# RMS-norm reciprocal root moved from ScalarE to VectorE, with regrouped early up-projection and low-rank matmuls and new adaLN pacing

A Trainium2 kernel in Tile, reviewed for correctness before it was run.

## The reference

~~~python
import jax
import jax.numpy as jnp
from jax import lax
import numpy as np
D_MODEL = 1024
BATCH = 1
SEQ = 256
DEPTH = 2
GRID_W = 64
CTX_LEN = 256
M_HEADS = 4
M_HEAD_DIM = 256
M_WIDTH = M_HEADS * M_HEAD_DIM
M_CHUNK = 64
M_CONV = 3
A_HEADS = 8
A_NOPE = 128
A_ROPE = 64
A_VDIM = 128
A_QRANK = 384
A_KVRANK = 256
A_QBLOCK = 128
AXIS_ROT = A_ROPE // 2
ROPE_THETA = 10000.0
D_FF = 2816
N_BRANCH = 2
N_MOD = 9
EPS = 1e-6
IN_GROUPS = (('m_q', M_WIDTH), ('m_k', M_WIDTH), ('m_v', M_WIDTH), ('m_o', M_WIDTH), ('m_gate', 4 * M_HEADS), ('a_cq', A_QRANK), ('a_ckv', A_KVRANK), ('a_kr', A_ROPE), ('br_gate', N_BRANCH * D_MODEL))
IN_WIDTH = 4 * M_WIDTH + 4 * M_HEADS + A_QRANK + A_KVRANK + A_ROPE + N_BRANCH * D_MODEL
ALL_GROUPS = ('m_q', 'm_k', 'm_v', 'm_o', 'm_gate', 'a_cq', 'a_ckv', 'a_kr', 'br_gate')
CTX_KV_GROUPS = ('m_k', 'm_v', 'm_gate', 'a_ckv', 'a_kr')
kernel_name = 'hybrid_mlstm_mla_macaron_dit'
def _rmsnorm(x, g):
    xf = x.astype(jnp.float32)
    y = xf * lax.rsqrt(jnp.mean(xf * xf, axis=-1, keepdims=True) + EPS)
    return (y * g.astype(jnp.float32)).astype(x.dtype)
def _modulate(h, shift, scale):
    return h * (1 + scale) + shift
def _swiglu(h, w_up, w_dn):
    a, b = jnp.split(h @ w_up, 2, axis=-1)
    return (jax.nn.silu(a) * b) @ w_dn
def _short_conv(x, w):
    pad = M_CONV // 2
    T = x.shape[1]
    xp = jnp.pad(x, ((0, 0), (pad, pad), (0, 0)))
    return sum(xp[:, i:i + T] * w[i] for i in range(M_CONV))
def _project(h, w_in, names):
    sizes = dict(IN_GROUPS)
    offs, o = {}, 0
    for name, n in IN_GROUPS:
        offs[name] = o
        o += n
    w = w_in if names == ALL_GROUPS else jnp.concatenate([w_in[:, offs[k]:offs[k] + sizes[k]] for k in names], axis=1)
    z = h @ w
    cuts = np.cumsum([sizes[k] for k in names])[:-1].tolist()
    return dict(zip(names, jnp.split(z, cuts, axis=-1)))
def _rope_tables(row, col):
    inv = ROPE_THETA ** (-jnp.arange(0, AXIS_ROT, 2, dtype=jnp.float32) / AXIS_ROT)
    ang = jnp.concatenate([row[:, None] * inv, col[:, None] * inv], axis=-1)
    return jnp.cos(ang), jnp.sin(ang)
def _rope(x, cos, sin):
    xr = x.astype(jnp.float32).reshape(*x.shape[:-1], A_ROPE // 2, 2)
    x1, x2 = xr[..., 0], xr[..., 1]
    c, s = cos[:, None, :], sin[:, None, :]
    out = jnp.stack([x1 * c - x2 * s, x1 * s + x2 * c], axis=-1)
    return out.reshape(x.shape).astype(x.dtype)
def _mlstm_kvg(z, p):
    B, T = z['m_k'].shape[:2]
    k = jax.nn.silu(_short_conv(z['m_k'], p['w_conv'][:, M_WIDTH:])).reshape(B, T, M_HEADS, M_HEAD_DIM)
    v = z['m_v'].reshape(B, T, M_HEADS, M_HEAD_DIM)
    g = (z['m_gate'] + p['b_gate']).reshape(B, T, 2, 2, M_HEADS)
    return k, v, g
def _mlstm_q(z, p):
    B, T = z['m_q'].shape[:2]
    q = jax.nn.silu(_short_conv(z['m_q'], p['w_conv'][:, :M_WIDTH])) * (M_HEAD_DIM ** -0.5)
    return q.reshape(B, T, M_HEADS, M_HEAD_DIM)
def _mlstm_scan(k, v, ig, fg, state, q=None):
    B, T, H, dh = k.shape
    nc = T // M_CHUNK
    def chunks(a):
        a = a.astype(jnp.float32).reshape(B, nc, M_CHUNK, H, *a.shape[3:])
        return jnp.moveaxis(a, (1, 3), (0, 2))
    xs = (chunks(k), chunks(v), chunks(ig), chunks(jax.nn.log_sigmoid(fg.astype(jnp.float32))))
    if q is not None:
        xs = xs + (chunks(q),)
    tri = jnp.tril(jnp.ones((M_CHUNK, M_CHUNK), dtype=bool))
    def body(carry, xc):
        C, n, m = carry
        kc, vc, ic, lc = xc[:4]
        b = jnp.cumsum(lc, axis=-1)
        bL = b[..., -1]
        end_log = bL[..., None] - b + ic
        m_new = jnp.maximum(bL + m, jnp.max(end_log, axis=-1))
        a_state = jnp.exp(bL + m - m_new)
        w_end = jnp.exp(end_log - m_new[..., None])
        C_new = a_state[..., None, None] * C + jnp.einsum('bhs,bhsk,bhsv->bhkv', w_end, kc, vc)
        n_new = a_state[..., None] * n + jnp.einsum('bhs,bhsk->bhk', w_end, kc)
        new = (C_new, n_new, m_new)
        if q is None:
            return new, None
        qc = xc[4]
        dlog = jnp.where(tri, b[..., :, None] - b[..., None, :] + ic[..., None, :], -jnp.inf)
        inter = b + m[..., None]
        mj = jnp.maximum(inter, jnp.max(dlog, axis=-1))
        s = jnp.einsum('bhjd,bhsd->bhjs', qc, kc) * jnp.exp(dlog - mj[..., None])
        e_inter = jnp.exp(inter - mj)
        num = s @ vc + e_inter[..., None] * (qc @ C)
        den = jnp.sum(s, axis=-1) + e_inter * jnp.einsum('bhjk,bhk->bhj', qc, n)
        h = num / jnp.maximum(jnp.abs(den), jnp.exp(-mj))[..., None]
        return new, h
    state, hs = lax.scan(body, state, xs)
    if q is None:
        return state, None
    return state, jnp.moveaxis(hs, (0, 2), (1, 3)).reshape(B, T, H, dh)
def _identity(a):
    return a
def _flip(a):
    return a[:, ::-1]
def _mlstm_out(h, z, p):
    B, T = h.shape[:2]
    hn = _rmsnorm(h, p['g_mh'].reshape(M_HEADS, M_HEAD_DIM)).astype(z['m_o'].dtype).reshape(B, T, M_WIDTH)
    return jax.nn.sigmoid(z['m_o']) * hn
def _mla_kv(z, p, cos, sin):
    B, T = z['a_ckv'].shape[:2]
    kv = (_rmsnorm(z['a_ckv'], p['g_kva']) @ p['w_ukv']).reshape(B, T, A_HEADS, A_NOPE + A_VDIM)
    k_nope, v = kv[..., :A_NOPE], kv[..., A_NOPE:]
    k_rope = z['a_kr'][:, :, None, :]
    if cos is not None:
        k_rope = _rope(k_rope, cos, sin)
    k = jnp.concatenate([k_nope, jnp.broadcast_to(k_rope, (B, T, A_HEADS, A_ROPE))], axis=-1)
    return k, v
def _mla_q(z, p, cos, sin):
    B, T = z['a_cq'].shape[:2]
    q = (_rmsnorm(z['a_cq'], p['g_qa']) @ p['w_uq']).reshape(B, T, A_HEADS, A_NOPE + A_ROPE)
    q_nope, q_rope = q[..., :A_NOPE], q[..., A_NOPE:]
    if cos is not None:
        q_rope = _rope(q_rope, cos, sin)
    return jnp.concatenate([q_nope, q_rope], axis=-1)
def _attend(q, k, v):
    B, T, H, dqk = q.shape
    blk = min(A_QBLOCK, T)
    nb = T // blk
    scale = dqk ** -0.5
    qb = jnp.moveaxis(q.reshape(B, nb, blk, H, dqk), 1, 0)
    def one(qi):
        s = jnp.einsum('bqhd,bkhd->bhqk', qi, k).astype(jnp.float32) * scale
        pr = jax.nn.softmax(s, axis=-1).astype(v.dtype)
        return jnp.einsum('bhqk,bkhd->bqhd', pr, v)
    o = lax.map(one, qb)
    return jnp.moveaxis(o, 0, 1).reshape(B, T, H * v.shape[-1])
def _merge(hm, ha, z, p):
    g_m, g_a = jnp.split(jax.nn.sigmoid(z['br_gate']), N_BRANCH, axis=-1)
    return (g_m * (hm @ p['w_bm']) + g_a * (ha @ p['w_ba'])) @ p['w_out']
def _token_mix(hc, hx, p, cos, sin, ctx_out):
    zc = _project(hc, p['w_in'], ALL_GROUPS if ctx_out else CTX_KV_GROUPS)
    zx = _project(hx, p['w_in'], ALL_GROUPS)
    B = hx.shape[0]
    kc, vc, gc = _mlstm_kvg(zc, p)
    kx, vx, gx = _mlstm_kvg(zx, p)
    qc = _mlstm_q(zc, p) if ctx_out else None
    qx = _mlstm_q(zx, p)
    state0 = (jnp.zeros((B, M_HEADS, M_HEAD_DIM, M_HEAD_DIM), jnp.float32), jnp.zeros((B, M_HEADS, M_HEAD_DIM), jnp.float32), jnp.zeros((B, M_HEADS), jnp.float32))
    h_ctx, h_lat = 0.0, 0.0
    for d in range(2):
        f = _identity if d == 0 else _flip
        st_c, hcd = _mlstm_scan(f(kc), f(vc), f(gc[:, :, d, 0]), f(gc[:, :, d, 1]), state0, None if qc is None else f(qc))
        _, hxd = _mlstm_scan(f(kx), f(vx), f(gx[:, :, d, 0]), f(gx[:, :, d, 1]), st_c, f(qx))
        h_lat = h_lat + f(hxd)
        if ctx_out:
            h_ctx = h_ctx + f(hcd)
    k_c, v_c = _mla_kv(zc, p, None, None)
    k_x, v_x = _mla_kv(zx, p, cos, sin)
    a_lat = _attend(_mla_q(zx, p, cos, sin), jnp.concatenate([k_c, k_x], axis=1), jnp.concatenate([v_c, v_x], axis=1))
    y_lat = _merge(_mlstm_out(h_lat, zx, p), a_lat, zx, p)
    if not ctx_out:
        return None, y_lat
    a_ctx = _attend(_mla_q(zc, p, None, None), k_c, v_c)
    y_ctx = _merge(_mlstm_out(h_ctx, zc, p), a_ctx, zc, p)
    return y_ctx, y_lat
def setup_inputs(seed: int = 0) -> dict:
    key = jax.random.key(seed)
    ks = jax.random.split(key, 32)
    L, D = DEPTH, D_MODEL
    def nrm(k, shape, s):
        return s * jax.random.normal(k, shape, jnp.float32)
    def gain(k, shape):
        return 1.0 + 0.05 * jax.random.normal(k, shape, jnp.float32)
    ib = nrm(ks[20], (L, 2, M_HEADS), 0.1)
    fb = 3.0 + 3.0 * jax.random.uniform(ks[21], (L, 2, M_HEADS), jnp.float32)
    b_gate = jnp.stack([ib, fb], axis=2).reshape(L, 4 * M_HEADS)
    return {
        'x': nrm(ks[0], (BATCH, SEQ, D), 1.0),
        'c': nrm(ks[1], (BATCH, D), 1.0),
        'ctx': nrm(ks[2], (BATCH, CTX_LEN, D), 1.0),
        'c_ctx': nrm(ks[3], (D,), 1.0),
        'w_ada': nrm(ks[4], (L, D, N_MOD * D), 0.5 * D ** -0.5),
        'b_ada': nrm(ks[5], (L, N_MOD * D), 0.02),
        'g_n1': gain(ks[6], (L, D)),
        'g_n2': gain(ks[7], (L, D)),
        'g_n3': gain(ks[8], (L, D)),
        'w_ff1_up': nrm(ks[9], (L, D, 2 * D_FF), D ** -0.5),
        'w_ff1_dn': nrm(ks[10], (L, D_FF, D), D_FF ** -0.5),
        'w_ff2_up': nrm(ks[11], (L, D, 2 * D_FF), D ** -0.5),
        'w_ff2_dn': nrm(ks[12], (L, D_FF, D), D_FF ** -0.5),
        'w_in': nrm(ks[13], (L, D, IN_WIDTH), D ** -0.5),
        'b_gate': b_gate,
        'w_conv': nrm(ks[14], (L, M_CONV, 2 * M_WIDTH), M_CONV ** -0.5),
        'g_mh': gain(ks[15], (L, M_WIDTH)),
        'g_qa': gain(ks[16], (L, A_QRANK)),
        'g_kva': gain(ks[17], (L, A_KVRANK)),
        'w_uq': nrm(ks[18], (L, A_QRANK, A_HEADS * (A_NOPE + A_ROPE)), A_QRANK ** -0.5),
        'w_ukv': nrm(ks[19], (L, A_KVRANK, A_HEADS * (A_NOPE + A_VDIM)), A_KVRANK ** -0.5),
        'w_bm': nrm(ks[22], (L, M_WIDTH, D), M_WIDTH ** -0.5),
        'w_ba': nrm(ks[23], (L, A_HEADS * A_VDIM, D), (A_HEADS * A_VDIM) ** -0.5),
        'w_out': nrm(ks[24], (L, D, D), D ** -0.5),
        'g_final': gain(ks[25], (D,)),
    }
def reference(x, c, ctx, c_ctx, w_ada, b_ada, g_n1, g_n2, g_n3, w_ff1_up, w_ff1_dn, w_ff2_up, w_ff2_dn, w_in, b_gate, w_conv, g_mh, g_qa, g_kva, w_uq, w_ukv, w_bm, w_ba, w_out, g_final):
    S = x.shape[1]
    ROWS = S // GRID_W
    row = jnp.repeat(jnp.arange(ROWS, dtype=jnp.float32), GRID_W)
    col = jnp.tile(jnp.arange(GRID_W, dtype=jnp.float32), ROWS)
    cos, sin = _rope_tables(row, col)
    for l in range(DEPTH):
        last = l == DEPTH - 1
        p = {'w_in': w_in[l], 'b_gate': b_gate[l], 'w_conv': w_conv[l], 'g_mh': g_mh[l], 'g_qa': g_qa[l], 'g_kva': g_kva[l], 'w_uq': w_uq[l], 'w_ukv': w_ukv[l], 'w_bm': w_bm[l], 'w_ba': w_ba[l], 'w_out': w_out[l]}
        mx = [m[:, None, :] for m in jnp.split(jax.nn.silu(c) @ w_ada[l] + b_ada[l], N_MOD, axis=-1)]
        mc = jnp.split(jax.nn.silu(c_ctx) @ w_ada[l] + b_ada[l], N_MOD, axis=-1)
        x = x + 0.5 * mx[2] * _swiglu(_modulate(_rmsnorm(x, g_n1[l]), mx[0], mx[1]), w_ff1_up[l], w_ff1_dn[l])
        ctx = ctx + 0.5 * mc[2] * _swiglu(_modulate(_rmsnorm(ctx, g_n1[l]), mc[0], mc[1]), w_ff1_up[l], w_ff1_dn[l])
        y_ctx, y_lat = _token_mix(_modulate(_rmsnorm(ctx, g_n2[l]), mc[3], mc[4]), _modulate(_rmsnorm(x, g_n2[l]), mx[3], mx[4]), p, cos, sin, not last)
        x = x + mx[5] * y_lat
        x = x + 0.5 * mx[8] * _swiglu(_modulate(_rmsnorm(x, g_n3[l]), mx[6], mx[7]), w_ff2_up[l], w_ff2_dn[l])
        if not last:
            ctx = ctx + mc[5] * y_ctx
            ctx = ctx + 0.5 * mc[8] * _swiglu(_modulate(_rmsnorm(ctx, g_n3[l]), mc[6], mc[7]), w_ff2_up[l], w_ff2_dn[l])
    return _rmsnorm(x, g_final)
_drawn_inputs = setup_inputs
def setup_inputs(seed=0):
    import zlib
    import numpy as np
    out = dict(_drawn_inputs(seed))
    spreads = {}
    factors = {'g_n1': 5.148,
     'g_n2': 8.0,
     'g_n3': 5.458,
     'g_mh': 8.0,
     'g_qa': 8.0,
     'g_kva': 8.0,
     'w_uq': 2.687}
    for name, (base, spread) in spreads.items():
        noise = np.random.default_rng([zlib.crc32(name.encode()), seed]).standard_normal(out[name].shape)
        drawn = base * np.exp(spread * noise) if base else spread * noise
        out[name] = jnp.asarray(drawn.astype(out[name].dtype))
    for name, factor in factors.items():
        out[name] = (out[name] * factor).astype(out[name].dtype)
    return out
~~~

## The kernel before

This version passed the check below.

Parts that the change does not touch are left out, as marked.

~~~python
from itertools import chain, groupby
from contextlib import ExitStack, nullcontext
import numpy as np
import concourse.bass as bass
from concourse import mybir
F32 = mybir.dt.float32
F32R = mybir.dt.float32r
I32 = mybir.dt.int32
AF = mybir.ActivationFunctionType
ALU = mybir.AluOpType
AX = mybir.AxisListType
PSUM = bass.MemoryType.PSUM
P = 128
D = 1024
KB = D // P
T = 512
HALF = 256
DEPTH = 2
NH = 4
HD = 256
AH = 8
NOPE = 128
ROPE = 64
QR = 384
KVR = 256
DFF = 2816
FB = DFF // P
CH = FB // 2
NMOD = 9
EPS = 1e-6
GRID_W = 64
THETA = 10000.0
UW = 1024
CTX = slice(0, HALF)
LAT = slice(HALF, T)
MAGIC = 3072.0
RSQRT_BITS = float(0x5F3759DF)
AHEAD = 150
AHEAD_S = 110
SEVEN = ((0, 1), (1, 0))
FIRST = 4
STEPS = (FB - FIRST) // 2
CHUNKS = ((4, 1), (0, 4), (0, 4))
WB = 4
STB = 6
FEED = ((2, 10.5), (5, 10))
SLOW = (3, 2)
EARLY = 2
SOON = 40
BEFORE = {5: 1, 7: 1, 3: 1, 1: 6, 4: 6, 2: 7, 6: 7}
TAIL = 3
START = ((4, 4), (4, 4))
MARKS = (7, 7, 7, 7, 7, 7)
BEHIND = {5: 2, 7: 10}
PLAIN = (0, 0, 0, 1, 1, 1, 1, 0)
ROOM = (((1, 2, 2), (2, 4, 4), (3, 4, 4), (4, 4, 6), (4, 4, 8)), ((2, 4, 4), (2, 4, 8), (3, 4, 8), (4, 4, 8), (4, 4, 8)))
GATES = [32 * d + 64 * k + h for d in range(2) for k in range(2) for h in range(4)]
SEL = [0, 1, 2, 3, 32, 33, 34, 35]
def _columns():
    cols, n = {}, 0
    def add(key, width):
        nonlocal n
        cols[key] = n
# ... lines 64 to 75 left out
COLS, NCOL = _columns()
def _unit_index():
    idx, n = {}, 0
    for l in range(DEPTH):
        for ff in range(2):
# ... lines 81 to 102 left out
            if (l, ff) in SEVEN:
# ... lines 104 to 107 left out
                for t in range(STEPS):
                    for q in ("a11", "a12", "a21", "a22"):
                        idx[("up7", l, ff, t, q)] = n
                        n += 1
                for c in range(len(CHUNKS)):
                    for nb in range(KB):
                        idx[("dn7", l, ff, c, nb)] = n
# ... lines 115 to 126 left out
UNITS, NUNIT = _unit_index()
ADA = {g: 8 * i for i, g in enumerate([(0, g) for g in range(2, NMOD)] + [(1, g) for g in range(NMOD)])}
DN_SPLIT = ((0, 6), (6, CH))
def body(ctx, tc, A):
# ... lines 131 to 134 left out
    cp = ctx.enter_context(tc.tile_pool(name="const", bufs=1))
    wp = ctx.enter_context(tc.tile_pool(name="wp", bufs=3))
    ap_ = ctx.enter_context(tc.tile_pool(name="ap", bufs=54))
    sp = ctx.enter_context(tc.tile_pool(name="sp", bufs=4))
    pp = ctx.enter_context(tc.tile_pool(name="pp", bufs=8, space=PSUM))
    V, S, G, TE = nc.vector, nc.scalar, nc.gpsimd, nc.tensor
    def act(dt=F32, name="a"):
        return ap_.tile([P, 516], dt, tag="act", name=name)
    def psum(name="ps"):
        return pp.tile([P, 512], F32, tag="ps", name=name)
    hh = cp.tile([P, KB, T], F32R, name="hh")
    hl = cp.tile([P, KB, T], F32R, name="hl")
    vecs = cp.tile([P, NCOL], F32, name="vecs")
    consts = cp.tile([P, 2 * P + 2 * HALF], F32, name="consts")
    nc.sync.dma_start(vecs, vecs_d)
    xs = [act(F32, "x")[:, :T] for _ in range(KB)]
    for j in range(KB):
        nc.sync.dma_start(xs[j], xT[:, j, :])
    dp = ctx.enter_context(tc.tile_pool(name="dram", bufs=1, space=bass.MemoryType.DRAM))
    aside = dp.tile([P, KB, T], F32, name="aside")
    def put_aside():
        for j in range(KB):
            nc.sync.dma_start(aside[:, j, :], xs[j])
    def bring_back():
        for j in range(KB):
            xs[j] = act(F32, "x")[:, :T]
            nc.sync.dma_start(xs[j], aside[:, j, :])
    nc.sync.dma_start(consts, consts_d)
    ident = consts[:, 0:P]
    swap = consts[:, P : 2 * P]
    ones = cp.tile([P, P], F32, name="ones")
    G.memset(ones, 1.0)
    cosT = consts[:, 2 * P : 2 * P + HALF]
    sinT = consts[:, 2 * P + HALF :]
    epsc = cp.tile([P, 1], F32, name="epsc")
    G.memset(epsc, EPS)
    sel_s = cp.tile([100, 8], F32, name="sel_s")
    sel = cp.tile([100, 8], F32R, name="sel")
    spread = cp.tile([P, P], F32, name="spread")
    zo = cp.tile([P, 2, 4], F32, name="zo")
    G.memset(zo, 0.0)
    G.memset(zo[:, :, 0:1], 1.0)
    gmh = cp.tile([P, DEPTH, KB], F32, name="gmh")
    for l in range(DEPTH):
        c = COLS["g_mh", l]
        V.tensor_scalar(gmh[:, l, :], vecs[:, c : c + KB], 0.5, None, ALU.mult)
    def vcol(key, i=0):
        c = COLS[key] + i
        return vecs[:, c : c + 1]
    def pair(n):
        if n <= HALF:
            t = act(F32R, "hl")
            return t[:, :n], t[:, HALF : HALF + n]
        return act(F32R, "hi")[:, :n], act(F32R, "lo")[:, :n]
    def split(src, n, hi_lo=None, scale=None):
        hi, lo = pair(n) if hi_lo is None else hi_lo
        if scale is None:
            S.activation(hi, src, AF.Copy)
            V.tensor_tensor(lo, src, hi.bitcast(F32), ALU.subtract)
        else:
            S.activation(hi, src, AF.Copy, scale=scale)
            V.scalar_tensor_tensor(lo, src, scale, hi.bitcast(F32), ALU.mult, ALU.subtract)
        return hi, lo
    ahead = [1]
    behind = []
    gates = []
    def load(dst, src):
        with tc.issue_after(behind.pop(0)) if behind else nullcontext():
            nc.sync.dma_start(dst, src)
    def unit(key, n, kb):
        with tc.high_priority(offset=ahead[0]):
            st = wp.tile([P, UW], F32, tag="st", name="st", bufs=STB)
            load(st[:, :n], wall[UNITS[key], :, :n])
            hi = wp.tile([P, UW], F32R, tag="wh", name="wh", bufs=WB)
            lo = wp.tile([P, UW], F32R, tag="wl", name="wl", bufs=WB)
# ... lines 210 to 216 left out
    def units(keys, n, kb):
# ... lines 218 to 222 left out
        return res
    def mm3(ps, lhs, rhs, lsl=slice(None), rsl=slice(None), late=False):
        n = len(lhs)
        steps = [(k, *p) for k in range(n) for p in ((0, 0), (1, 0), (0, 1))]
        if late:
            steps.sort(key=lambda t: t[2])
        for i, (k, a, b) in enumerate(steps):
            TE.matmul(ps, lhs[k][a][:, lsl], rhs[k][b][:, rsl], start=i == 0, stop=i == 3 * n - 1)
    def mmu(parts, keys, n, kb, rhs, flip=False, turns=True):
        k0, nk = 0, len(rhs)
        for key in keys:
# ... lines 234 to 251 left out
            k0 += kb
    def run(gen):
        for _ in gen:
            pass
    held = [None]
    def need_ln():
        if held[0] != "ln":
            held[0] = "ln"
            held[1:] = [tc.keep_in_program_order(S.preload_act_table_set("natural_log_exp_and_others"))]
    def ln(out, src, **kw):
        need_ln()
        with tc.issue_after(held[1].ins):
# ... lines 264 to 271 left out
    mhalf = cp.tile([P, 2, 72], F32, name="mhalf")
    for l in range(DEPTH):
        for s in range(2):
            mods[l, s] = cp.tile([P, 72], F32, name=f"mod{l}{s}")
# ... lines 276 to 284 left out
    def ada_first():
        scp = cp.tile([P, KB, 4], F32R, name="scp")
        sc3 = sc.rearrange("p (k s) -> p k s", s=2)
        split(sc3, 16, (scp[:, :, 0:2], scp[:, :, 2:4]))
        bias = cp.tile([P, 16], F32, name="bias")
# ... lines 290 to 328 left out
    def ada_block(cb, l, g, j, sts):
        t = g * 8 + j
        streams = streams_of(l, g)
        for q, st in enumerate(sts):
            for s in streams:
                o = st if s == streams[-1] else act(F32, "junk")[:, :512]
                dst = mhalf[:, s, t : t + 1] if q else mods[l, s][:, t : t + 1]
                V.scalar_tensor_tensor(o, st, 0.5, cb[s, q], ALU.mult, ALU.mult, accum_out=dst)
    def ada_group_end(l, g):
        streams = streams_of(l, g)
# ... lines 339 to 348 left out
    class Ada:
        def __init__(self, l, groups, ahead):
            self.todo = [(l, g, j) for g in groups for j in range(8)]
            self.n, self.done, self.loaded, self.ahead = len(self.todo), 0, [], ahead
            self.cb = None
        def load(self, upto):
            while len(self.loaded) < min(upto, self.n):
                self.loaded.append(ada_load(*self.todo[len(self.loaded)]))
        def begin(self):
            l, g, _ = self.todo[0]
            self.cb = silu_rows(streams_of(l, g))
        def run(self, frac):
            if self.cb is None:
                self.begin()
            while self.done < min(self.n, round(frac * self.n)):
                self.load(self.done + self.ahead)
                l, g, j = self.todo[self.done]
                ada_block(self.cb, l, g, j, self.loaded[self.done])
                if j == 7:
                    ada_group_end(l, g)
                self.done += 1
            self.load(self.done + self.ahead)
    def mod(l, s, g, j):
        return mods[l, s][:, g * 8 + j : g * 8 + j + 1]
    def newton(r, ss, n, width, t=None):
        t = act(F32, "nw")[:, :n] if t is None else t
        V.scalar_tensor_tensor(t, ss, width * EPS, r, ALU.add, ALU.mult)
        V.scalar_tensor_tensor(t, t, -0.5 / width, r, ALU.mult, ALU.mult)
        V.scalar_tensor_tensor(r, t, 1.5, r, ALU.add, ALU.mult)
    def rstd_of(sq_sum, n, width):
        ps = psum("nps")
        parts = sq_sum if isinstance(sq_sum, list) else [sq_sum]
        for i, t in enumerate(parts):
            TE.matmul(ps[:, :n], ones, t, start=i == 0, stop=i + 1 == len(parts))
        r = act(F32, "rstd")[:, :n]
        ln(r, ps[:, :n], bias=epsc, scale=1.0 / width)
        S.activation(r, r, AF.Exp, scale=-0.5)
        newton(r, ps[:, :n], n, width)
        return r
    class Norm:
        def __init__(self, cols):
            self.cols, self.sums = cols, []
        def add(self, j):
            sq = act(F32, "sq")[:, :HALF]
            S.activation(sq, xs[j][:, self.cols], AF.Square)
            if not self.sums or j == KB - 1:
                self.sums.append(sq)
            else:
                V.tensor_tensor(self.sums[0], self.sums[0], sq, ALU.add)
        def rstd(self):
            return rstd_of(self.sums, HALF, D)
    def norm_apply(nm, l, s, g, r=None):
        r = nm.rstd() if r is None else r
        marks = []
        for j in range(KB):
            t = act(F32, "nt")[:, :HALF]
            mark = V.scalar_tensor_tensor(t, xs[j][:, nm.cols], mod(l, s, g + 1, j), r, ALU.mult, ALU.mult)
            hi, sh = hh[:, j, nm.cols], mod(l, s, g, j)
            mark2 = S.activation(hi, t, AF.Identity, bias=sh)
            V.scalar_tensor_tensor(hl[:, j, nm.cols], t, sh, hi.bitcast(F32), ALU.add, ALU.subtract)
            marks.append((mark2.ins, mark.ins))
# ... lines 410 to 412 left out
    pending = []
    def flush():
        while pending:
            pending.pop()()
    def residual(ps, pcols, nb, l, s, g):
        cols = (CTX, LAT)[s]
        V.scalar_tensor_tensor(xs[nb][:, cols], ps[:, pcols], mod(l, s, g, nb), xs[nb][:, cols], ALU.mult, ALU.add)
    def mm_streams(ps, lhs, rhs, ks, start, stop):
        todo = [(k, a, b, s) for k in ks for a, b in ((0, 0), (1, 0), (0, 1)) for s in (0, 1)]
        for i, (k, a, b, s) in enumerate(todo):
            TE.matmul(
                ps[:, s * HALF : (s + 1) * HALF], lhs[k][a], rhs[k][s][b],
                start=start and i == 0, stop=stop and i + 1 == len(todo), skip_group_check=True,
            )
    def last_blocks(make, rhs, streams, l, g, norms, norm, tail=2):
        n = T if len(streams) == 2 else HALF
        c0 = 0 if len(streams) == 2 else HALF
        whole = KB if norms is None else KB - tail
        if norms is not None:
            need_ln()
        split_rhs = isinstance(rhs[0], dict)
        opened = {}
        if split_rhs:
            ks = range(len(rhs))
            for nb in range(2):
                opened[nb] = psum("dn"), make(nb)
                mm_streams(*opened[nb], rhs, ks[:-2], True, False)
        for nb in range(whole):
            if nb in opened:
                ps, lhs = opened[nb]
                mm_streams(ps, lhs, rhs, ks[-2:], False, True)
            elif split_rhs:
                lhs = make(nb)
                ps = psum("dn")
                mm_streams(ps, lhs, rhs, ks, True, True)
            else:
                lhs = make(nb)
                ps = psum("dn")
                mm3(ps[:, :n], lhs, rhs)
            for s in streams:
                residual(ps, slice(s * HALF - c0, (s + 1) * HALF - c0), nb, l, s, g)
                if norms is not None:
                    norms[s].add(nb)
        lhs = [make(nb) for nb in range(whole, KB)]
        for s in reversed(streams):
            for i, nb in enumerate(range(whole, KB)):
                ps = psum("dn")
                if split_rhs:
                    mm3(ps[:, :HALF], lhs[i], [r[s] for r in rhs])
                else:
                    mm3(ps[:, :HALF], lhs[i], rhs, rsl=slice(s * HALF - c0, (s + 1) * HALF - c0))
                if s == 0 and i == 0:
                    norm(1)
                residual(ps, slice(0, HALF), nb, l, s, g)
                norms[s].add(nb)
        if norms is not None:
            s = streams[0]
            if s == 0:
                pending.append(lambda: norm(0))
            else:
                norm(1)
    def gated(pa, pb, w, dst):
        t = act(F32, "sg")[:, :w]
        silu2(t, pa[:, :w])
        V.scalar_tensor_tensor(t, t, 0.5, pb[:, :w], ALU.mult, ALU.mult)
        gh, gl = dst
        S.activation(gh, t, AF.Copy)
        V.tensor_tensor(gl, t, gh.bitcast(F32), ALU.subtract)
    def up(part, keys, dst):
        w = part.stop - part.start
        pa, pb = psum("pa"), psum("pb")
        run(mmu([(pa[:, :w], slice(0, P), True), (pb[:, :w], slice(P, 2 * P), True)], keys, UW, 4, hpairs(part), turns=False))
        gated(pa, pb, w, dst)
    def up_early(part, jobs):
        w, hp = part.stop - part.start, hpairs(part)
        banks = [(psum("pa"), psum("pb")) for _ in jobs]
        for b in (0, 1):
            for (lhs, _), pair_ in zip(jobs, banks):
                for i, ps in enumerate(pair_):
                    sl = slice(i * P, (i + 1) * P)
                    for k in range(KB):
                        for a in (0, 1) if b == 0 else (0,):
                            TE.matmul(
                                ps[:, :w], lhs[k][a][:, sl], hp[k][b],
                                start=b + k + a == 0, stop=b == 1 and k == KB - 1, skip_group_check=True,
                            )
                    flush()
        for (_, dst), (pa, pb) in zip(jobs, banks):
            gated(pa, pb, w, dst)
    def ff(l, f, streams, queue, after):
        g0 = 0 if f == 0 else 6
        cols = slice(0, T) if len(streams) == 2 else LAT
        n = T if len(streams) == 2 else HALF
        step = [0.0]
        def drip(w):
            step[0] += w
            if queue:
                queue.run(min(1.0, step[0] / (CH - 1 if queue.n == KB else 2 * CH + 0.7 * (2 * KB - 3))))
        def at(dst, part):
            return [d[:, part.start - cols.start : part.stop - cols.start] for d in dst]
        for c in range(2):
            blocks = range(c * CH, (c + 1) * CH)
            keys = {i: [("up", l, f, i, u) for u in range(2)] for i in blocks}
            gs = [pair(n) for _ in blocks]
            early = []
            if c == 0:
                for i in blocks[:2]:
                    early.append((i, units(keys[i], UW, 4)))
                    if ahead[0] > 1:
                        ahead[0] = EARLY
                for part in (LAT, CTX) if len(streams) == 2 else (LAT,):
                    up_early(part, [(lhs, at(gs[i], part)) for i, lhs in early])
                drip(2.0)
            for i in blocks[len(early) :]:
                up(cols, keys[i], at(gs[i - c * CH], cols))
                drip(1.0)
                ahead[0] = AHEAD
            def make(nb, c=c):
                r = []
                for u, (a, b) in enumerate(DN_SPLIT):
                    r += units([("dn", l, f, c, nb, u)], (b - a) * P, b - a)
                drip(0.7)
                return r
            norms = {s: Norm((CTX, LAT)[s]) for s in streams} if c else None
            last_blocks(make, gs, streams, l, g0 + 2, norms, lambda s: after(norms[s], s))
        if queue:
            queue.run(1.0)
    hx, snaps, waiting = {}, {}, []
    def settle(after=None):
        while waiting:
            waiting.pop(0)(after)
    def shifted(nm, l, s, g):
        r = nm.rstd()
        h = {}
        for a in range(2):
            for q in range(2):
                h[a, q] = t = act(F32, "h7")[:, :T].rearrange("p (k t) -> p k t", k=2)
                j0 = 4 * a + 2 * q
                for i in range(2):
                    j = j0 + i
                    V.scalar_tensor_tensor(t[:, i], xs[j][:, nm.cols], mod(l, s, g + 1, j), r, ALU.mult, ALU.mult)
                    hi, sh = hh[:, j, nm.cols], mod(l, s, g, j)
                    S.activation(hi, t[:, i], AF.Identity, bias=sh)
                    V.scalar_tensor_tensor(hl[:, j, nm.cols], t[:, i], sh, hi.bitcast(F32), ALU.add, ALU.subtract)
        for (a, q), t in h.items():
# ... lines 558 to 566 left out
    def differences():
        L, C = hx.pop(1), hx.pop(0)
# ... lines 569 to 590 left out
    class Step:
# ... lines 592 to 597 left out
        def fresh(self, n, q):
            self.st[n] = wp.tile([P, UW], F32, tag="st", name="st", bufs=STB)
# ... lines 600 to 604 left out
        def weights(self, r):
            with tc.high_priority(offset=AHEAD_S):
# ... lines 607 to 622 left out
                hi = wp.tile([P, UW], F32R, tag="wh", name="wh", bufs=WB)
                lo = wp.tile([P, UW], F32R, tag="wl", name="wl", bufs=WB)
# ... lines 625 to 630 left out
        def product(self, r, mark):
# ... lines 632 to 637 left out
            todo = [(k, p, x, y) for k in range(4) for p in range(2) for x, y in ((0, 0), (0, 1), (1, 0))]
            for i, (k, p, x, y) in enumerate(todo):
                with tc.issue_after(mark) if mark and i == 0 else nullcontext():
                    mm = TE.matmul(
                        ps[:, p * HALF : (p + 1) * HALF], w[x][:, p, k], hx["op", r][k][y],
                        start=new and i == 0, stop=i + 1 == len(todo), skip_group_check=True,
                    )
            self.after(r)
# ... lines 646 to 648 left out
        def out(self, s, t, b):
            V.scalar_tensor_tensor(t, t, -0.5, b, ALU.mult, ALU.mult)
            def parts(after=None):
                hi, lo = (act(F32R, n)[:, :T] for n in ("gh", "gl"))
                parts7(t, hi, lo, after)
                for i in range(2):
                    self.dst[i][s] = hi[:, i * HALF : (i + 1) * HALF], lo[:, i * HALF : (i + 1) * HALF]
            waiting.append(parts)
        def after(self, r):
            v, ps = self.v, self.ps
            if r in (1, 6, 7):
                with tc.high_priority(offset=SOON):
                    v[r] = self.tile("s" + "abc"[(1, 6, 7).index(r)])
# ... lines 662 to 664 left out
            if r == 2:
                v[2] = self.tile("a7")
                with tc.high_priority(offset=SOON):
                    V.tensor_tensor(v[2], ps[2], v[1], ALU.add)
            if r in (2, 6) and 2 in v and 6 in v:
                with tc.high_priority(offset=SOON):
                    V.tensor_tensor(ps[2], ps[3], v[6], ALU.add)
            if r == 6:
                v["lat"] = self.tile("t7")
                with tc.issue_after(snaps[6]):
                    tanh_half(v["lat"], v[2])
                V.scalar_tensor_tensor(v["lat"], v["lat"], 1.0, v[2], ALU.add, ALU.mult)
            elif r == 7:
                v["b"] = self.tile("b7")
                V.tensor_tensor(v["b"], ps[3], v[7], ALU.add)
            elif r == 3:
                v["ctx"] = self.tile("t7")
                silu2(v["ctx"], ps[2])
                self.out(0, v["ctx"], v["b"])
            elif r == 4:
                self.out(1, v["lat"], ps[1])
    def ff7(l, f, queue, after):
        g0 = 0 if f == 0 else 6
        done = [0.0]
        def drip(w):
            done[0] += w
            if queue:
                queue.run(min(1.0, done[0] / (STEPS + len(CHUNKS) * KB * 2 / 7 - 0.6)))
        steps = [Step(l, f, t) for t in range(STEPS)]
        t0, mark = 0, None
        for c, (first, n) in enumerate(CHUNKS):
            gs = []
            if first:
                keys = [[("up", l, f, i, u) for u in range(2)] for i in range(first)]
                early = [(i, units(keys[i], UW, 4)) for i in range(2)]
                gs += [{}, {}]
                for s, part in ((1, LAT), (0, CTX)):
                    for g in gs:
                        g[s] = pair(HALF)
                    up_early(part, [(lhs, gs[i][s]) for i, lhs in early])
                    if s and queue:
                        queue.begin()
                rest = differences()
                next(rest)
                for i in range(2, first):
                    gs.append(pair(T))
                    up(slice(0, T), keys[i], gs[i])
                next(rest, None)
                gs[2:] = [{s: [x[:, (CTX, LAT)[s]] for x in g] for s in (0, 1)} for g in gs[2:]]
            mine = steps[t0 : t0 + n]
            t0 += n
            for st in mine:
                t = st.t
                order = [(t, 6), (t + 1, 5), (t, 7), (t, 3), (t + 1, 1), (t, 4), (t + 1, 2)]
                if t == 0:
                    order = [(0, 5), (0, 1), (0, 2)] + order
                if t == STEPS - 1:
                    order = [(t, 6), (t, 7), (t, 3), (t, 4)]
                for u, r in order:
                    mark = steps[u].product(r, mark)
                    drip(1 / 7)
                gs += st.dst
            settle()
            def make(nb, c=c, nk=len(gs)):
                r = units([("dn7", l, f, c, nb)], nk * P, nk)
                drip(2 / 7)
                return r
            norms = {s: Norm((CTX, LAT)[s]) for s in (0, 1)} if c + 1 == len(CHUNKS) else None
            last_blocks(make, gs, [0, 1], l, g0 + 2, norms, lambda s: after(norms[s], s), 3)
        if queue:
            queue.run(1.0)
    def mix(l, after):
        last = l == DEPTH - 1
        allc = slice(0, T)
        qc = LAT if last else allc
        qn = qc.stop - qc.start
        q0 = qc.start
        hall, hq = hpairs(allc), hpairs(qc)
        two = (slice(0, P), slice(P, 2 * P))
        qstr = (1,) if last else (0, 1)
        ready = {}
        if not last:
            put_aside()
        class Feed:
            def __init__(self):
                self.items, self.chains, self.slow, self.done = [], [], [], set()
                self.pumps = 0
            def add(self, key, gen):
# ... lines 753 to 755 left out
            def draw(self, chains, n):
                while n and chains:
                    key, gen = chains[0]
                    try:
                        next(gen)
                        n -= 1
                    except StopIteration:
                        chains.pop(0)
                        self.done.add(key)
            def pump(self, n=1):
                self.draw(self.chains, n)
# ... lines 767 to 770 left out
            def advance(self, i):
                key, gen = self.items[i]
                try:
                    next(gen)
                    return True
                except StopIteration as e:
                    self.items.pop(i)
                    if e.value is None:
                        self.done.add(key)
                    else:
                        self.chain(key, e.value)
                    return False
            def step(self, n=1, open_=lambda key: True):
                while n:
                    i = next((i for i, (key, _) in enumerate(self.items) if open_(key)), None)
                    if i is None:
                        return
                    n -= self.advance(i)
# ... lines 789 to 798 left out
        pump = feed.pump
        def banks():
            if qn == T:
                ps = [psum("p0"), psum("p1")]
# ... lines 803 to 807 left out
        def pairs2(his, los):
            return list(zip(halves(his), halves(los)))
        def split_gen(jobs, scale=None):
            for src, hi, _ in jobs:
                S.activation(hi, src, AF.Copy, scale=1.0 if scale is None else scale)
# ... lines 813 to 819 left out
        def conv_start(ps):
# ... lines 821 to 824 left out
            return cpd
        def conv_gen(jobs, scale):
            mid = []
            for cpd, wc, _, _ in jobs:
# ... lines 829 to 857 left out
        def gate_chain(f, i_, e):
# ... lines 859 to 872 left out
            G.memset(rows(bl), 0.0)
            def scan(dst, src0, src1, d, cols, init, op0, op1):
                a = 32 * d
                o, p, q = dst[a : a + 4, cols], src0[a : a + 4, cols], src1[a : a + 4, cols]
# ... lines 877 to 893 left out
            edge = sp.tile([36, 3], F32, tag="edge", name="edge")
# ... lines 895 to 926 left out
        def gate_cols():
            feed.until("gate rows")
            nm, pk1, pk2, pk3 = ready["gate"]
            colA = sp.tile([P, 4, 4, 4], F32, tag="colA", name="colA", bufs=1)
            colE = sp.tile([P, 2, 4, 4], F32, tag="colE", name="colE", bufs=1)
            colM = sp.tile([P, 4, 2, 4], F32, tag="colM", name="colM", bufs=1)
# ... lines 933 to 952 left out
        def lowrank_squares(blocks, n):
# ... lines 954 to 964 left out
            return raw, acc
        def lowrank(raw, acc, n, width, gkey):
            r = rstd_of(acc, n, width)
            for k, r_ in enumerate(raw):
# ... lines 969 to 972 left out
        def rope_gen(z, c0, then):
# ... lines 974 to 984 left out
            yield from then
        def head_parts(z, dst):
            own = slice(0, 64), slice(64, 128)
            for a, t in zip(own, dst):
# ... lines 989 to 993 left out
        def head_qkv(h):
# ... lines 995 to 997 left out
            K = [(act(F32R, "kh")[:, :T], act(F32R, "kl")[:, :T]) for _ in range(2)]
# ... lines 999 to 1006 left out
            Q = pairs2(his, los)
# ... lines 1008 to 1043 left out
        class Head:
            def __init__(self, h):
                self.h, self.pm, self.e, self.pp = h, {}, {}, {}
                self.ht = [act(F32, "ht") for _ in qstr]
                self.ssq = sp.tile([P, 4], F32, tag="ssq", name="ssq")
                self.rr = sp.tile([P, 8], F32, tag="rr", name="rr")
# ... lines 1050 to 1082 left out
            def scores(self, s, sbs):
                Q, K, _ = ready["qkv", self.h]
# ... lines 1085 to 1136 left out
            def scale(self):
                js = slice(q0 // P, 4)
                rs = sp.tile([P, 4], F32, tag="rs", name="rs")
                nw = sp.tile([P, 4], F32, tag="nw", name="nw")
                half_bits = sp.tile([P, 4], I32, tag="hb", name="hb")
# ... lines 1142 to 1236 left out
        def mla():
            def scores(p, hd, s):
# ... lines 1239 to 1250 left out
                for qb in range(2):
                    mx.append(sp.tile([P, 3], F32, tag="mx", name="mx", bufs=8))
# ... lines 1253 to 1255 left out
                for qb in range(2):
                    pr.append(act(F32, "pr")[:, :nk])
                    S.activation(pr[qb], ps[qb], AF.Exp, bias=mx[qb][:, 0:1], scale=scale, accum_out=mx[qb][:, 1:2])
                    pump()
                for qb in range(2):
                    V.reciprocal(mx[qb][:, 2:3], mx[qb][:, 1:2])
                    S.activation(pr[qb], pr[qb], AF.Copy, scale=mx[qb][:, 2:3])
                    pump()
                return pr
            def turn(s, probs):
                jobs = []
                for kp in range(2 if s else 1):
                    pt = psum("pT")
                    for k in range(2):
                        for qb in range(2):
                            TE.transpose(
                                pt[:, k * HALF + qb * P : k * HALF + (qb + 1) * P],
                                probs[qb][:, (2 * kp + k) * P : (2 * kp + k + 1) * P],
                                ident,
                            )
                    jobs.append((pt, *pair(T)))
                for _ in split_gen(jobs):
                    pump()
                return [j[1:] for j in jobs]
            def values(p, hd, s, pt):
                vv = ready["mla", p][3]
                lhs, rhs = [], []
                for kp, (hi, lo) in enumerate(pt):
                    for k in range(2):
                        c = slice(k * HALF + hd * P, k * HALF + (hd + 1) * P)
                        lhs.append((vv[kp][0][:, c], vv[kp][1][:, c]))
                        rhs.append((hi[:, k * HALF : (k + 1) * HALF], lo[:, k * HALF : (k + 1) * HALF]))
                ps = psum("ho")
                mm3(ps[:, :HALF], lhs, rhs)
                if has[2 * p] is None:
                    has[2 * p : 2 * p + 2] = halves([act(F32, "ha") for _ in range(qn // HALF)])
                S.activation(has[2 * p + hd][:, s * HALF - q0 : (s + 1) * HALF - q0], ps[:, :HALF], AF.Copy)
            todo = [(p, hd, s) for p in range(AH // 2) for hd in range(2) for s in reversed(qstr)]
            probs = []
            for job in todo[:2]:
                probs.append(scores(*job))
                yield
            for i, job in enumerate(todo):
                pt = turn(job[2], probs.pop(0))
                yield
                if i + 2 < len(todo):
                    probs.append(scores(*todo[i + 2]))
                    yield
                values(*job, pt)
                if i + 1 == len(todo) or todo[i + 1][0] != job[0]:
                    ready.pop(("mla", job[0]))
        hms, has = [None] * (2 * NH), [None] * AH
        lhs = [units([(k, l, 0), (k, l, 1)], UW, 4) for k in ("cq01", "cq2kr")]
        pk = psum("kr")
        pq = [psum("cq") for _ in range(3)]
        for cols in (LAT, CTX):
            h_ = hpairs(cols)
            if cols == LAT or not last:
                for b in range(3):
                    mm3(pq[b][:, cols.start - q0 : cols.stop - q0], lhs[b // 2], h_, lsl=two[b % 2], late=True)
                    if b == 1:
                        flush()
            mm3(pk[:, cols], lhs[1], h_, lsl=two[1], late=True)
        sq = lowrank_squares([t[:, :qn] for t in pq], qn)
        z = act(F32, "krz")[:, :T]
        S.activation(z[0:64], pk[0:64], AF.Copy)
        S.activation(z[64:128], pk[0:64], AF.Copy)
        gz = act(F32, "gz")[:, :T]
        S.activation(gz[64:80], pk[64:80], AF.Copy)
        ps = [psum("ckv"), psum("ckv")]
        run(mmu([(ps[b], two[b], True) for b in range(2)], [("ckv", l, 0), ("ckv", l, 1)], UW, 4, hall))
        kr = act(F32R, "krh")[:, :T], [act(F32R, "krl")[:, :T] for _ in range(2)]
        own = slice(0, 64), slice(64, 128)
        def key_parts():
            S.activation(kr[0], z, AF.Copy)
            yield
            for hd in range(2):
                V.tensor_tensor(kr[1][hd][own[hd]], z[own[hd]], kr[0][own[hd]].bitcast(F32), ALU.subtract)
                yield
        for hd in range(2):
            G.memset(kr[1][hd][own[1 - hd]].bitcast(F32), 0.0)
# ... lines 1337 to 1341 left out
        feed.step(START[last][0])
        run(rope)
        ckv = lowrank(*sq, T, KVR, "g_kva")
        feed.step(START[last][1])
# ... lines 1346 to 1356 left out
        def room_for(head):
            q, o, b = ROOM[last][head + 1]
            top = {"qkv": q, "o": o, "br": b}
            return lambda key: key[0] not in top or key[1] < top[key[0]]
        due = 0.0
        for h, rate in chain(((-1, FEED[last][0]) for _ in mla()), ((h, FEED[last][1]) for h in mlstm())):
# ... lines 1363 to 1366 left out
        has = [split(t, qn) for t in has]
        hms = [split(t, qn, scale=gmh[:, l, i : i + 1]) for i, t in enumerate(hms)]
        for nb in range(KB):
            feed.until(("br", nb))
            gt = ready.pop(("br", nb))
            for src, key, g in ((has, "ba", gt[1]), (hms, "bm", gt[0])):
                ps = psum(key)
                run(mmu([(ps[:, :qn], slice(0, P), True)], [(key, l, nb)], UW, 8, src))
                V.scalar_tensor_tensor(g, g, 1.0, ps[:, :qn], ALU.add, ALU.mult)
            V.tensor_tensor(gt[0], gt[0], gt[1], ALU.add)
# ... lines 1377 to 1386 left out
    sc = cp.tile([P, 16], F32, name="sc")
# ... lines 1388 to 1406 left out
    def normed(l, f, g):
        do = seven if (l, f) in SEVEN else norm_apply
        return lambda nm, s: do(nm, l, s, g)
    def half(l, f, queue, after):
        if (l, f) in SEVEN:
            ff7(l, f, queue, after)
# ... lines 1413 to 1419 left out
def _pack(I):
# ... lines 1421 to 1503 left out
    consts = np.concatenate([eye, swap, np.tile(cos, (2, 1)), np.tile(sin, (2, 1))], 1)
# ... lines 1505 to 1511 left out
def kernel(**inputs):
# ... lines 1513 to 1517 left out
    aps = {
        k: nc.dram_tensor(k, a.shape, mybir.dt.from_np(a.dtype), kind="ExternalInput").ap()
        for k, a in arrays.items()
    }
    aps["out"] = nc.dram_tensor("out", (P, KB, HALF), F32, kind="ExternalOutput").ap()
# ... lines 1523 to 1528 left out
~~~

## The change

The change takes the Ln/Exp pair out of `rstd_of` and forms the reciprocal root on the Vector engine: a seed from one `tensor_scalar`, then one Newton step with the square root of the width folded into its constants. This drops `epsc`, and `last_blocks` no longer has to preload the logarithm table. `up_early` now keeps both halves of a block in one PSUM bank. `up_early` and the first products of `mix` run all hi·hi terms before lo·hi and hi·lo; in `mix` the low part of the activations is needed later. The pace of the adaLN queue in `ff7` is retuned to lean more on the down-projections.

~~~diff
--- before.py
+++ after.py
@@ -165,10 +165,8 @@
     ones = cp.tile([P, P], F32, name="ones")
     G.memset(ones, 1.0)
     cosT = consts[:, 2 * P : 2 * P + HALF]
     sinT = consts[:, 2 * P + HALF :]
-    epsc = cp.tile([P, 1], F32, name="epsc")
-    G.memset(epsc, EPS)
     sel_s = cp.tile([100, 8], F32, name="sel_s")
     sel = cp.tile([100, 8], F32R, name="sel")
     spread = cp.tile([P, P], F32, name="spread")
     zo = cp.tile([P, 2, 4], F32, name="zo")
@@ -379,12 +377,13 @@
         ps = psum("nps")
         parts = sq_sum if isinstance(sq_sum, list) else [sq_sum]
         for i, t in enumerate(parts):
             TE.matmul(ps[:, :n], ones, t, start=i == 0, stop=i + 1 == len(parts))
-        r = act(F32, "rstd")[:, :n]
-        ln(r, ps[:, :n], bias=epsc, scale=1.0 / width)
-        S.activation(r, r, AF.Exp, scale=-0.5)
-        newton(r, ps[:, :n], n, width)
+        r, t, w = act(F32, "rstd")[:, :n], act(F32, "nw")[:, :n], float(width) ** 0.5
+        V.tensor_scalar(r, ps[:, :n], width * EPS, -0.5, ALU.add, ALU.mult)
+        V.scalar_tensor_tensor(t, ps[:, :n], width * EPS, r, ALU.add, ALU.mult)
+        V.scalar_tensor_tensor(t, t, -0.5 * w, r, ALU.mult, ALU.mult)
+        V.scalar_tensor_tensor(r, t, 1.5 * w, r, ALU.add, ALU.mult)
         return r
     class Norm:
         def __init__(self, cols):
             self.cols, self.sums = cols, []
@@ -427,10 +426,8 @@
     def last_blocks(make, rhs, streams, l, g, norms, norm, tail=2):
         n = T if len(streams) == 2 else HALF
         c0 = 0 if len(streams) == 2 else HALF
         whole = KB if norms is None else KB - tail
-        if norms is not None:
-            need_ln()
         split_rhs = isinstance(rhs[0], dict)
         opened = {}
         if split_rhs:
             ks = range(len(rhs))
@@ -484,22 +481,19 @@
         run(mmu([(pa[:, :w], slice(0, P), True), (pb[:, :w], slice(P, 2 * P), True)], keys, UW, 4, hpairs(part), turns=False))
         gated(pa, pb, w, dst)
     def up_early(part, jobs):
         w, hp = part.stop - part.start, hpairs(part)
-        banks = [(psum("pa"), psum("pb")) for _ in jobs]
-        for b in (0, 1):
-            for (lhs, _), pair_ in zip(jobs, banks):
-                for i, ps in enumerate(pair_):
-                    sl = slice(i * P, (i + 1) * P)
-                    for k in range(KB):
-                        for a in (0, 1) if b == 0 else (0,):
-                            TE.matmul(
-                                ps[:, :w], lhs[k][a][:, sl], hp[k][b],
-                                start=b + k + a == 0, stop=b == 1 and k == KB - 1, skip_group_check=True,
-                            )
-                    flush()
-        for (_, dst), (pa, pb) in zip(jobs, banks):
-            gated(pa, pb, w, dst)
+        banks = [psum("pab") for _ in jobs]
+        order = [(a, b, n, i, k) for a, b in ((0, 0), (1, 0), (0, 1)) for n in range(len(jobs)) for i in (0, 1) for k in range(KB)]
+        for a, b, n, i, k in order:
+            TE.matmul(
+                banks[n][:, i * w : (i + 1) * w], jobs[n][0][k][a][:, i * P : (i + 1) * P], hp[k][b],
+                start=a + b + i + k == 0, stop=b + i == 2 and k == KB - 1, skip_group_check=True,
+            )
+            if k == KB - 1:
+                flush()
+        for (_, dst), ps in zip(jobs, banks):
+            gated(ps[:, :w], ps[:, w : 2 * w], w, dst)
     def ff(l, f, streams, queue, after):
         g0 = 0 if f == 0 else 6
         cols = slice(0, T) if len(streams) == 2 else LAT
         n = T if len(streams) == 2 else HALF
@@ -688,9 +682,9 @@
         done = [0.0]
         def drip(w):
             done[0] += w
             if queue:
-                queue.run(min(1.0, done[0] / (STEPS + len(CHUNKS) * KB * 2 / 7 - 0.6)))
+                queue.run(min(1.0, done[0] / (STEPS * 0.6 + len(CHUNKS) * KB * 0.5 - 0.6)))
         steps = [Step(l, f, t) for t in range(STEPS)]
         t0, mark = 0, None
         for c, (first, n) in enumerate(CHUNKS):
             gs = []
@@ -721,14 +715,14 @@
                 if t == STEPS - 1:
                     order = [(t, 6), (t, 7), (t, 3), (t, 4)]
                 for u, r in order:
                     mark = steps[u].product(r, mark)
-                    drip(1 / 7)
+                    drip(0.6 / 7)
                 gs += st.dst
             settle()
             def make(nb, c=c, nk=len(gs)):
                 r = units([("dn7", l, f, c, nb)], nk * P, nk)
-                drip(2 / 7)
+                drip(0.5)
                 return r
             norms = {s: Norm((CTX, LAT)[s]) for s in (0, 1)} if c + 1 == len(CHUNKS) else None
             last_blocks(make, gs, [0, 1], l, g0 + 2, norms, lambda s: after(norms[s], s), 3)
         if queue:
@@ -1309,14 +1303,20 @@
         pk = psum("kr")
         pq = [psum("cq") for _ in range(3)]
         for cols in (LAT, CTX):
             h_ = hpairs(cols)
+            outs = [(pk[:, cols], 1, two[1])]
             if cols == LAT or not last:
-                for b in range(3):
-                    mm3(pq[b][:, cols.start - q0 : cols.stop - q0], lhs[b // 2], h_, lsl=two[b % 2], late=True)
-                    if b == 1:
+                outs = [(pq[b][:, cols.start - q0 : cols.stop - q0], b // 2, two[b % 2]) for b in range(3)] + outs
+            for a, b in ((0, 0), (1, 0), (0, 1)):
+                for n, (o, u, sl) in enumerate(outs):
+                    for k in range(KB):
+                        TE.matmul(
+                            o, lhs[u][k][a][:, sl], h_[k][b],
+                            start=a + b + k == 0, stop=b == 1 and k == KB - 1, skip_group_check=True,
+                        )
+                    if n == 1:
                         flush()
-            mm3(pk[:, cols], lhs[1], h_, lsl=two[1], late=True)
         sq = lowrank_squares([t[:, :qn] for t in pq], qn)
         z = act(F32, "krz")[:, :T]
         S.activation(z[0:64], pk[0:64], AF.Copy)
         S.activation(z[64:128], pk[0:64], AF.Copy)
~~~

## The check

The check is the build for the chip, then a run in the instruction-level simulator with its race detector on. The run must end, and the outputs must be finite and agree with the reference within bounds. The ways it can end:

A. it passes
B. a data race: two accesses to the same memory (SBUF, PSUM or DRAM) that nothing orders, a PSUM bank conflict among them
C. a semaphore race: a wait that different increments can meet, or an increment or clear that is not ordered with a wait and can change what the wait sees
D. deadlock or hang: instructions wait on each other for ever, whether the build finds the cycle, the simulator stops, or the run times out
E. NaN or inf turns up in an output or on the way
F. wrong values: finite, but they differ from the reference by more than the check allows
G. a read of memory that was never written or still holds another tile's data, or an access out of bounds
H. the build refuses the kernel: no space, an operand or instruction that the hardware rules do not allow, or a check of the builder such as low-precision accumulation
I. the chip stops the program with an error

## The review, before the run

**PSUM in `up_early`.** Each job now has one bank, and `w` is 256 for both LAT and CTX, so `2 * w` = 512 fp32 fills it exactly.
- `start=a + b + i + k == 0` is true once per bank, on its first matmul. The `i == 1` columns then find clear written-bits and overwrite, as the Trainium skill's PSUM page describes. `mm_streams` already relies on this.
- `stop=b + i == 2 and k == KB - 1` is true once, on the last matmul of the bank.
- The three (a, b) terms match the old ones: hi·hi, lo·hi, hi·lo. Both `gated` slices are right.
- ACT and DVE read the same bank, but the DVE read needs `t` from `silu2`, and Tile orders same-bank pairs.

**PSUM in `mix`.** `pk` and the three `pq` are separate banks, so interleaving over `outs` never opens two groups in one bank. The CTX `start` clears LAT's bits only after LAT's last accumulation. With `last`, the CTX pass has `pk` alone and never reaches `n == 1`, but LAT has already flushed.

**Slots.** `up_early` holds two banks instead of four. `mix` holds four plus `nps`, of eight. The four `wh`/`wl` tiles are held across both column halves, as before. `rstd_of` still takes two `act` tiles. No new slot cycle is visible.

**adaLN pacing.** The new total is 9·0.6 + 24·0.5 = 17.4 against a divisor of 16.8. The queue is therefore complete at the last `make`, before `norm(1)` reads the next group. At the first residual the fraction falls from 2.0/15.26 = 0.131 to 1.857/16.8 = 0.111. Neither finishes a first group of eight unless the queue is longer than about 60, so that residual cannot depend on it.

**Tables and names.** `ln` still calls `need_ln` itself, so `held[1]` exists when it is used. A use of `epsc` in the unseen lines would be a build error, but nothing shown uses it.

**Numerics of `rstd_of`: the least trusted place.** The seed is `V.tensor_scalar(r, ps[:, :n], width * EPS, -0.5, ALU.add, ALU.mult)`. With s = ss + width·EPS this gives r = −0.5·s. The next three lines are a Newton step for s^(−1/2), scaled by √width. They are right only if r is already near s^(−1/2), which would need a power or a bit-trick seed.

For the first norm, x is about unit normal, so s ≈ 1024 and w = 32:
- r = −512, where about 0.031 is needed.
- t = s·r ≈ −5.2e5.
- t·(−16)·r ≈ −4.3e9.
- (t + 48)·r ≈ 2.2e12, where the true rstd is about 1.

One Newton step from that seed diverges. No later line repairs it, and `rstd_of` serves `Norm.rstd` and `lowrank`.

The error then grows:
- `norm_apply` gives h of order 1e13 with the enlarged `g_n1`.
- `gated` multiplies two such numbers, giving about 1e26.
- After the down-projection and the adaLN gate, `residual` leaves xs near 1e25, still finite.
- The next `Norm.add` runs `AF.Square` on that. About 1e50 is past the fp32 maximum of 3.4e38, so `sq` is inf.
- `rstd_of` then returns inf. The hi part becomes ±inf, and the `hl` subtraction `t + sh - hi` is inf − inf = NaN.
- The NaN goes through `mix` into xs and the output.

The values therefore leave the finite range within layer 0, before any comparison with the reference. Ordering and allocation give no earlier stop.

A 1%, B 1%, C 0.5%, D 2%, E 84%, F 8%, G 1%, H 2%, I 0.5%.

Forecast: E.

## The result

The version produced NaN or inf.

~~~text
NonfiniteError: dt.float32@x_75_set:[[516, 128], [1, 256]]_acted has 32767 nonfinite elements, 99.9969482421875%
~~~

## The repair

A later version passed the same check. Against the failing version:

~~~diff
--- before.py
+++ after.py
@@ -160,18 +160,20 @@
             xs[j] = act(F32, "x")[:, :T]
             nc.sync.dma_start(xs[j], aside[:, j, :])
     nc.sync.dma_start(consts, consts_d)
     ident = consts[:, 0:P]
     swap = consts[:, P : 2 * P]
     ones = cp.tile([P, P], F32, name="ones")
     G.memset(ones, 1.0)
     cosT = consts[:, 2 * P : 2 * P + HALF]
     sinT = consts[:, 2 * P + HALF :]
+    epsc = cp.tile([P, 1], F32, name="epsc")
+    G.memset(epsc, EPS)
     sel_s = cp.tile([100, 8], F32, name="sel_s")
     sel = cp.tile([100, 8], F32R, name="sel")
     spread = cp.tile([P, P], F32, name="spread")
     zo = cp.tile([P, 2, 4], F32, name="zo")
     G.memset(zo, 0.0)
     G.memset(zo[:, :, 0:1], 1.0)
     gmh = cp.tile([P, DEPTH, KB], F32, name="gmh")
     for l in range(DEPTH):
         c = COLS["g_mh", l]
@@ -372,23 +374,22 @@
         t = act(F32, "nw")[:, :n] if t is None else t
         V.scalar_tensor_tensor(t, ss, width * EPS, r, ALU.add, ALU.mult)
         V.scalar_tensor_tensor(t, t, -0.5 / width, r, ALU.mult, ALU.mult)
         V.scalar_tensor_tensor(r, t, 1.5, r, ALU.add, ALU.mult)
     def rstd_of(sq_sum, n, width):
         ps = psum("nps")
         parts = sq_sum if isinstance(sq_sum, list) else [sq_sum]
         for i, t in enumerate(parts):
             TE.matmul(ps[:, :n], ones, t, start=i == 0, stop=i + 1 == len(parts))
-        r, t, w = act(F32, "rstd")[:, :n], act(F32, "nw")[:, :n], float(width) ** 0.5
-        V.tensor_scalar(r, ps[:, :n], width * EPS, -0.5, ALU.add, ALU.mult)
-        V.scalar_tensor_tensor(t, ps[:, :n], width * EPS, r, ALU.add, ALU.mult)
-        V.scalar_tensor_tensor(t, t, -0.5 * w, r, ALU.mult, ALU.mult)
-        V.scalar_tensor_tensor(r, t, 1.5 * w, r, ALU.add, ALU.mult)
+        r = act(F32, "rstd")[:, :n]
+        ln(r, ps[:, :n], bias=epsc, scale=1.0 / width)
+        S.activation(r, r, AF.Exp, scale=-0.5)
+        newton(r, ps[:, :n], n, width)
         return r
     class Norm:
         def __init__(self, cols):
             self.cols, self.sums = cols, []
         def add(self, j):
             sq = act(F32, "sq")[:, :HALF]
             S.activation(sq, xs[j][:, self.cols], AF.Square)
             if not self.sums or j == KB - 1:
                 self.sums.append(sq)
@@ -421,18 +422,20 @@
         for i, (k, a, b, s) in enumerate(todo):
             TE.matmul(
                 ps[:, s * HALF : (s + 1) * HALF], lhs[k][a], rhs[k][s][b],
                 start=start and i == 0, stop=stop and i + 1 == len(todo), skip_group_check=True,
             )
     def last_blocks(make, rhs, streams, l, g, norms, norm, tail=2):
         n = T if len(streams) == 2 else HALF
         c0 = 0 if len(streams) == 2 else HALF
         whole = KB if norms is None else KB - tail
+        if norms is not None:
+            need_ln()
         split_rhs = isinstance(rhs[0], dict)
         opened = {}
         if split_rhs:
             ks = range(len(rhs))
             for nb in range(2):
                 opened[nb] = psum("dn"), make(nb)
                 mm_streams(*opened[nb], rhs, ks[:-2], True, False)
         for nb in range(whole):
             if nb in opened:
~~~

## Which parts matter

Each of these was run through the same check:

- only the part of the repair at lines 169 to 169 (from `sel_s = cp.tile([100, 8], F32, name="sel_s")`) of the failing version: produced NaN or inf, as before
- only the part of the repair at lines 430 to 430 (from `split_rhs = isinstance(rhs[0], dict)`) of the failing version: produced NaN or inf, as before
- the repair without its part at lines 381 to 385 (from `r, t, w = act(F32, "rstd")[:, :n], act(F32, "nw")[:, :n], float(width)`) of the failing version: produced NaN or inf, as before
- the repair without its part at lines 430 to 430 (from `split_rhs = isinstance(rhs[0], dict)`) of the failing version: passed the check

## Why

**The fault.** The fault is in the new seed in `rstd_of`:

`V.tensor_scalar(r, ps[:, :n], width * EPS, -0.5, ALU.add, ALU.mult)`

With s = ss + width·EPS, this computes r = −0.5·s. No power or root is taken. The next three lines form √width·r·(1.5 − 0.5·s·r²), one Newton step for s^(−1/2) scaled by √width. Iterated, that step converges to the positive root for 0 < r < √(3/s) and diverges for |r| > √(5/s). Here r is negative, and s·r² is enormous.

**Arithmetic.** For width 1024, w = 32 and s ≈ 1024:
- r = −512, where about 0.031 was needed.
- t = s·r ≈ −5.2e5.
- t·(−16)·r = −4·s³ ≈ −4.3e9.
- (t + 48)·r ≈ 2·s⁴ ≈ 2.2e12, where the true reciprocal root mean square is about 1.

**How it becomes non-finite.** `norm_apply` multiplies x by this factor, and the gain `g_n1`, enlarged 5.148 times, takes h to about 1e13. `gated` multiplies two values of that size, which gives about 1e26. After the down-projection and the adaLN gate, `residual` leaves xs at roughly 1e24 to 1e25, still finite. `Norm.add` then runs `S.activation(sq, xs[j][:, self.cols], AF.Square)`. Any |x| above about 1.8e19 squares past the fp32 maximum.

**The tool's message.** It names an `x` access of 128 rows with step 516 and 256 columns. That is an `act` tile read over one half, as `xs[j][:, self.cols]` reads it. If the suffix `_acted` means the value after the activation function, the message points to this Square, because `Norm.add` is the only activation on `xs` in the printed code. One finite element out of 32768 fits: one x near zero squared without overflow. A NaN arriving through a matmul would tend to spoil a whole row or column. The meaning of the suffix is an inference.

**The repair.** The part at lines 381 to 385 brings back `ln(r, ps[:, :n], bias=epsc, scale=1.0 / width)`, the `Exp` with scale −0.5, and `newton`. The Ln/Exp pair supplies a seed already close to (s/width)^(−1/2), and `newton` only polishes it. This cures the fault, since the value itself is right again.

The runs decide which parts count:
- The repair without this part still gave NaN or inf, so the part is necessary.
- The `epsc` part alone did not help. It is there because the restored `ln` call names `epsc`, which the failing version no longer defines. The `rstd_of` part without `epsc` was not run.
- The `need_ln()` call in `last_blocks` alone did not help, and the repair without it passed. It has no part in the fault; `ln` calls `need_ln` itself.

The single-bank `up_early`, the reordered products in `mix` and the new `drip` weights all remain in the version that passed, so they are not the cause.

**Not settled.** The message does not show which stream or block the named tile belongs to. Keeping the VectorE form with a true s^(−1/2) seed would fit the following three lines, but that was not run.

## On a chip

The harm would be real on a chip: the Trainium skill's VectorE page gives fp32 internal arithmetic, so the same lines would yield a factor near 1e12 and later an overflow. The finite check only reports it early; this rests on the code's arithmetic and that page, and no chip run is shown.

## The review in hindsight

The forecast was right in cause and letter. The deciding step was to put one real number through the four new lines: "r = −512, where about 0.031 is needed". The review worked out what the seed line gives, noted what the last three lines require, "right only if r is already near s^(−1/2)", and so saw that the seed line does not provide it.

It then followed the magnitude to the first overflow instead of stopping at wrong values. It named the place, "The next `Norm.add` runs `AF.Square` on that", which agrees with the most natural reading of the tool's message. That second step separated E from F.

Its clearances of `up_early`, the `mix` products and the pacing are borne out, because all three stay in the version that passed. It also noted that `ln` calls `need_ln` itself, and the repair without the `need_ln()` part did pass.

## What to carry to other kernels

When a change replaces the seed of a Newton iteration, put one typical value through the new seed line and compare it with the root that the iteration should reach. A correct refinement step does not rescue a seed outside its range of convergence; here one step turned −512 into about 2e12. Then follow the size of the error through gains, products and squares to see whether it ends as wrong finite values or passes the fp32 maximum first.
